# A change to a kernel

A Trainium2 kernel in Tile for eight cores. Each change is traced through the code before it is run; then its result is given, and at the end why.

## The inputs

From the reference program:

~~~python
D_MODEL = 1024
BATCH = 1
SEQ = 256
DEPTH = 2
CHUNK = 64
MEM_LEN = 256
D_MIX = D_MODEL
D_POOL = D_MIX // 4
D_SCONV = (D_MIX - D_POOL) // 2
D_CONF = D_MIX - D_POOL - D_SCONV
POOL_WINDOWS = (2, 4, 8, 16)
N_POOL_GROUPS = len(POOL_WINDOWS)
POOL_GROUP = D_POOL // N_POOL_GROUPS
SCONV_WIDTH = 3
CONF_WIDTH = 31
SPLITS = (D_POOL, D_POOL + D_SCONV, D_POOL + 2 * D_SCONV, D_POOL + 3 * D_SCONV,
          D_POOL + 3 * D_SCONV + D_CONF)
D_IN = D_POOL + 3 * D_SCONV + 2 * D_CONF
N_MEM_HEADS = 4
MEM_HEAD_DIM = D_MODEL // N_MEM_HEADS
D_FF = 2816
N_EXPERTS = 8
TOP_K = 2
D_FF_EXPERT = 3584
N_DENSE = (DEPTH + 1) // 2
N_MOE = DEPTH // 2
EPS = 1e-6
kernel_name = "hybrid_pool_sconv_conformer_moe_trunk"
_drawn_inputs = setup_float32
def setup_float32(seed: int = 0) -> dict:
    key = jax.random.key(0)
    ks = jax.random.split(key, 32)
    def nrm(k, shape, scale):
        return jax.random.normal(k, shape, dtype=jnp.float32) * scale
    def gain(k, shape):
        return 1.0 + 0.1 * jax.random.normal(k, shape, dtype=jnp.float32)
    L = DEPTH
    return {
        'x': nrm(ks[0], (BATCH, SEQ, D_MODEL), 1.0),
        'mem': nrm(ks[1], (BATCH, MEM_LEN, D_MODEL), 1.0),
        'mix_norm_g': gain(ks[2], (L, D_MODEL)),
        'w_in': nrm(ks[3], (L, D_MODEL, D_IN), D_MODEL ** -0.5),
        'pool_w': nrm(ks[4], (L, N_POOL_GROUPS, POOL_GROUP, POOL_GROUP), POOL_GROUP ** -0.5),
        'pool_scale': gain(ks[5], (L, D_POOL)),
        'sconv_w': nrm(ks[6], (L, SCONV_WIDTH, D_SCONV), SCONV_WIDTH ** -0.5),
        'conf_w': nrm(ks[7], (L, CONF_WIDTH, D_CONF), CONF_WIDTH ** -0.5),
        'conf_b': nrm(ks[8], (L, D_CONF), 0.02),
        'conf_ln_g': gain(ks[9], (L, D_CONF)),
        'conf_ln_b': nrm(ks[10], (L, D_CONF), 0.02),
        'group_norm_g': gain(ks[11], (L, D_MIX)),
        'w_out': nrm(ks[12], (L, D_MIX, D_MODEL), D_MIX ** -0.5),
        'mem_norm_g': gain(ks[13], (D_MODEL,)),
        'w_mem_kv': nrm(ks[14], (D_MODEL, 2 * D_MODEL), D_MODEL ** -0.5),
        'xattn_norm_g': gain(ks[15], (L, D_MODEL)),
        'w_q': nrm(ks[16], (L, D_MODEL, D_MODEL), D_MODEL ** -0.5),
        'w_o': nrm(ks[17], (L, D_MODEL, D_MODEL), D_MODEL ** -0.5),
        'ffn_norm_g': gain(ks[18], (L, D_MODEL)),
        'w_gu_dense': nrm(ks[19], (N_DENSE, D_MODEL, 2 * D_FF), D_MODEL ** -0.5),
        'w_down_dense': nrm(ks[20], (N_DENSE, D_FF, D_MODEL), D_FF ** -0.5),
        'w_router': nrm(ks[21], (N_MOE, D_MODEL, N_EXPERTS), D_MODEL ** -0.5),
        'w_gu_moe': nrm(ks[22], (N_MOE, N_EXPERTS, D_MODEL, 2 * D_FF_EXPERT), D_MODEL ** -0.5),
        'w_down_moe': nrm(ks[23], (N_MOE, N_EXPERTS, D_FF_EXPERT, D_MODEL), D_FF_EXPERT ** -0.5),
        'final_norm_g': gain(ks[24], (D_MODEL,)),
    }
def setup_float32(seed=0):
    import zlib
    import numpy as np
    out = dict(_drawn_inputs(seed))
    spreads = {}
    factors = {'xattn_norm_g': 2.779}
    for name, (base, spread) in spreads.items():
        noise = np.random.default_rng([zlib.crc32(name.encode()), seed]).standard_normal(out[name].shape)
        drawn = base * np.exp(spread * noise) if base else spread * noise
        out[name] = __import__('jax').numpy.asarray(drawn.astype(out[name].dtype))
    for name, factor in factors.items():
        out[name] = (out[name] * factor).astype(out[name].dtype)
    return out
def setup_inputs():
    return {k: jnp.asarray(v).astype(jnp.bfloat16) for k, v in setup_float32(0).items()}
~~~

## The kernel

This version passes the check below. Parts that the changes do not touch are left out, as marked.

~~~python
import contextlib
import numpy as np
import concourse.bass as bass
import concourse.tile as tile
from concourse import mybir
BF = mybir.dt.bfloat16
F32 = mybir.dt.float32
ACT = mybir.ActivationFunctionType
ALU = mybir.AluOpType
AX = mybir.AxisListType
G8 = [list(range(8))]
M8 = ("core_a", "core_b", "hbm")
EPS = 1e-6
D, T = 1024, 256
FF = 2816
FE = 3584
KB = 1024
WINDOW = 6
S_MAIN = 96
S_MORE = ((96, 128), (224, 32))
def input_shard_spec():
    return {
# ... lines 23 to 35 left out
NCB = 128 + 128 + 128 + 256 + 2
def _consts_bf():
    ident = np.eye(128, dtype=np.float32)
    tri = np.triu(np.ones((128, 128), np.float32), 1)
    ones = np.ones((128, 128), np.float32)
    iota = np.tile(np.arange(256, dtype=np.float32)[None, :], (128, 1))
    ind1 = np.zeros((128, 2), np.float32)
    ind1[64:96, 0] = 1.0
    ind1[0:48, 1] = 1.0
    return np.concatenate([ident, tri, ones, iota, ind1], axis=1)
def _pool_mats():
    m = np.zeros((4, 128, 2, 256), np.float32)
    for g, w in enumerate((2, 4, 8, 16)):
        a = np.zeros((256, 256), np.float32)
        for t in range(256):
            lo = max(0, t - w + 1)
            a[lo:t + 1, t] = 1.0 / min(t + 1, w)
            a[t, t] -= 1.0
        m[g] = a.reshape(2, 128, 256).transpose(1, 0, 2)
    return m
def kernel(tc, ins, outs):
    import ml_dtypes
# ... lines 58 to 61 left out
    ET = mybir.EngineType
    with tc.sbuf_pool(name="pp", bufs=1) as pp, tc.sbuf_pool(name="big", bufs=1) as big, \
            tc.psum_pool(name="ps", bufs=5) as psp, \
            tc.manual_schedule(engines={ET.PE, ET.Activation, ET.DVE}), contextlib.ExitStack() as stack:
        V, A, PE, P_ = nc.vector, nc.scalar, nc.tensor, nc.gpsimd
        tt, stt, ts = V.tensor_tensor, V.scalar_tensor_tensor, V.tensor_scalar
        act, mm = A.activation, PE.matmul
        def ps(shape, dt=F32, name="ps"):
            return psp.tile(shape, dt, name=name, tag="ps", bufs=5)
        def pl_(shape, dt=F32, name="pl"):
            return psp.tile(shape, dt, name=name, tag="lg", bufs=2)
        class Region:
            def __init__(self, base, size):
                self.base, self.size, self.cur = base, size, 0
            def reset(self, cur=0):
                self.cur = cur
            def __call__(self, shape, dt, name):
                n = int(np.prod(shape[1:])) * (4 if dt == F32 else 2)
                n = (n + 31) // 32 * 32
                assert self.cur + n <= self.size, (name, self.cur, n, self.size)
                t = big.tile(shape, dt, name=name, offset=self.base + self.cur)
                self.cur += n
                return t
        RA = Region(0, 80 * KB)
        RD = Region(112 * KB, 40 * KB)
        W = Region(152 * KB, 16 * KB)
        A.preload_act_table_set("natural_log_exp_and_others")
        CB = pp.tile([128, NCB], BF, name="CB")
        IDT = pp.tile([128, 128], BF, name="IDT")
        CF = pp.tile([128, 2], F32, name="CF")
        V.memset(CF[:, 0:1], EPS)
        V.memset(CF[:, 1:2], -float(np.log(16.0)))
        ident, tri, ones = IDT[:], CB[:, 128:256], CB[:, 256:384]
        iota, ind1 = CB[:, 384:640], CB[0:96, 640:642]
        epsc = CF[:, 0:1]
        wz = RA([128, 512], BF, "wz")
        V.memset(wz[:], 0.0)
        wmp = psp.tile([128, 512], F32, name="wmp", tag="wm", bufs=1)
        def warm(n, w=None):
            w = CB[:, 128:640] if w is None else w
            for _ in range(n):
                mm(wmp[:], w[:, 0:128], w, start=True, stop=True)
        bulk = []
        def wrow(dst, src):
            i = nc.sync.dma_start(dst, src)
            if len(bulk) >= WINDOW + 8:
                tc.add_manual_dep(i.ins, bulk[-WINDOW].ins.name,
                                  mybir.DependencyInfo(mybir.DependencyClass.Sync, mybir.DependencyReason.DATA),
                                  reason="bounds the bytes queued ahead of an exchange")
            bulk.append(i)
        xt = RA([128, 2, D], BF, "xt")
        for n in range(2):
            wrow(xt[:, n, :], ins["x"][0, n * 128:(n + 1) * 128, :])
        xn = RA([128, 2, D], BF, "xn")
        VR = RA([64, 128], BF, "VR")
        VA = RA([8, 128], BF, "VA")
        CW = RA([62, 384], BF, "CW")
        CFB = [R([1, 384], BF, f"CFB{l}") for l, R in ((0, RA), (1, RD))]
        A.dma_start(IDT[:], cstb[:, 0:128])
        A.dma_start(CW[:], ins["conf_w"][:, :, :].rearrange("l k c -> (l k) c"))
        V.memset(VR[:], 0.0)
        hpad = RA([128, 8, 288], BF, "hpad")
        V.memset(hpad[:, :, 0:32], 0.0)
        xalls = [pp.tile([128, 8, 288], BF, name=f"xall{i}") for i in range(2)]
        for t in xalls:
            V.memset(t[:, :, 0:32], 0.0)
        rx0 = pp.tile([128, 8, 256], BF, name="rx0")
        rx1 = pp.tile([128, 8, 256], BF, name="rx1")
        S8s = [pp.tile([128, 8, 2], F32, name=f"S8{i}") for i in range(2)]
        S16 = pp.tile([128, 8, 4], F32, name="S16")
        yc_all = pp.tile([128, 8, 96], BF, name="yc_all")
        cc = stack.enter_context(tc.collective(
            replica_groups=G8, sems=22,
            shared_outs=[xalls[0][:, :, 32:288], xalls[1][:, :, 32:288], rx0[:], rx1[:], S8s[0][:], S8s[1][:], S16[:], yc_all[:]]))
        sems = list(cc.sems)
        rbp = pp.tile([128, 288], F32, name="rbp")
        V.memset(rbp[:, 0:32], 0.0)
        P_.dma_start(VA[:], ins["mix_norm_g"][0:1, :].rearrange("l (k p) -> (l k) p", p=128))
        P_.dma_start(CB[:, 128:NCB], cstb[:, 128:NCB])
        rows = {}
        nrow = [0]
        def vrow(key, ap, n, c0=0, w=128, eng=None, at=None):
            r = nrow[0] if at is None else at
            (eng or P_).dma_start(VR[r:r + n, c0:c0 + w], ap)
            if at is None:
                rows[key] = r
                nrow[0] += n
        vrow("memg", ins["mem_norm_g"][:].rearrange("(k p) -> k p", p=128), 8)
        vrow("lng", ins["conf_ln_g"][:, :].rearrange("l (k p) -> (l k) p", p=128), 6)
        vrow("lnb", ins["conf_ln_b"][:, :].rearrange("l (k p) -> (l k) p", p=128), 6)
        for l in range(2):
            P_.dma_start(CFB[l][:], ins["conf_b"][l:l + 1, :])
        vrow("xag", ins["xattn_norm_g"][:, :], 2)
        vrow("ffg", ins["ffn_norm_g"][:, :], 2)
        vrow("fing", ins["final_norm_g"][:].rearrange("(o p) -> o p", o=1), 1)
        vrow("scw", ins["sconv_w"][:, :, :].rearrange("l k c -> (l k) c"), 6, 0, 48)
        vrow("psc", ins["pool_scale"][:, :], 2, 64, 32)
# ... lines 159 to 162 left out
        def load_wc(l, R):
            w = ins["w_in"][l, :, :].rearrange("(k p) c -> p k c", p=128)
            Wc[l] = []
            for k2 in range(4):
                t = R([128, 2, 768], BF, f"wc{l}{k2}")
                if l == 0:
                    wrow(t[:], w[:, 2 * k2:2 * k2 + 2, 1408:2176])
                else:
                    for i in range(2):
                        wrow(t[:, i, :], w[:, 2 * k2 + i, 1408:2176])
                Wc[l].append(t)
        def load_wab(l, R):
            w = ins["w_in"][l, :, :].rearrange("(k p) c -> p k c", p=128)
            Wab[l] = R([128, 8, 144], BF, f"wab{l}")
            for i, base in enumerate((256, 640, 1024)):
                wrow(Wab[l][:, :, 48 * i:48 * i + 48], w[:, :, bass.ds(sp_pid * 48 + base, 48)])
            Wp[l] = R([128, 8, 64], BF, f"wp{l}")
            wrow(Wp[l][:], w[:, :, bass.ds((sp_pid // 2) * 64, 64)])
            PW[l] = R([64, 32], BF, f"pw{l}")
            wrow(PW[l][:], ins["pool_w"][l, 0, :, :])
        def load_out(l, R):
            wo = ins["w_out"][l, :, :]
            Woc[l] = R([128, 3, 128], BF, f"woc{l}")
            wrow(Woc[l][:], wo[640:1024, :].rearrange("(k p) c -> p k c", p=128))
            Woab[l] = R([96, 8, 128], BF, f"woab{l}")
            wrow(Woab[l][0:48, :, :], wo[256:640, :].rearrange("(r p) c -> p r c", p=48))
            wrow(Woab[l][64:96, :, :], wo[0:256, :].rearrange("(r p) c -> p r c", p=32))
        def load_attn(l, R):
            Wq[l] = R([128, 8, 256], BF, f"wq{l}")
            for k in range(0, 8, 2):
                wrow(Wq[l][:, k:k + 2, :], ins["w_q"][l, k * 128:(k + 2) * 128, :].rearrange("(k p) c -> p k c", p=128))
            Wo[l] = R([128, 8, 128], BF, f"wo{l}")
            for k in range(0, 8, 4):
                wrow(Wo[l][:, k:k + 4, :], ins["w_o"][l, k * 128:(k + 4) * 128, :].rearrange("(k p) c -> p k c", p=128))
        load_wc(0, RA)
        sp_pid = nc.sync.partition_id()
        dv_pid = V.partition_id()
        dv_half = V.snap(dv_pid % 2)
        pe_pid = PE.partition_id()
        pe_half = PE.snap((pe_pid % 2) * 128)
        pe_win = PE.snap(pe_pid * 32 + 2)
        load_wab(0, RA)
        xres0 = RA([128, 2, 128], BF, "xres0")
        vrow("mixg1", ins["mix_norm_g"][1:2, bass.ds(sp_pid * 128, 128)], 1, eng=nc.sync)
        vrow("gnab", ins["group_norm_g"][:, bass.ds(sp_pid * 48 + 256, 48)], 2, 0, 48, eng=nc.sync)
        vrow(None, ins["group_norm_g"][:, bass.ds(sp_pid * 32, 32)], 2, 64, 32, eng=nc.sync, at=rows["gnab"])
        wrow(xres0[:], ins["x"][0, :, bass.ds(sp_pid * 128, 128)].rearrange("(n p) d -> p n d", p=128))
        PM = RD([128, 2, 256], BF, "PM")
# ... lines 211 to 236 left out
        wrt = pp.tile([128, 8, 9], BF, name="wrt")
# ... lines 238 to 242 left out
        GW, DW = {}, {}
        SLOT = {0: 5, 1: 6, 2: 0, 3: 1, 4: 2, 5: 3, 6: 4}
        def load_gu(j):
            t = big.tile([128, 2, 8, 512], BF, name=f"gw{j}", offset=SLOT[j] * 16 * KB)
            for b in range(2):
                for k in range(8):
                    wrow(t[:, b, k, :], wgu[:, k, b * FE + j * 512:b * FE + (j + 1) * 512])
            GW[j] = t
        def load_dn(j):
            t = big.tile([128, 4, D], BF, name=f"dw{j}", offset=(112 + 8 * j) * KB)
            for i in range(4):
                for h in range(2):
                    wrow(t[:, i, h * 512:(h + 1) * 512], wdn[:, 4 * j + i, h * 512:(h + 1) * 512])
            DW[j] = t
        load_gu(0)
        load_gu(1)
        def rsqrt(dst, src, n):
            act(dst, src, ACT.Ln, bias=epsc[0:src.shape[0], :], scale=1.0 / n)
            act(dst, dst, ACT.Exp, scale=-0.5)
        def sigmoid_of(dst, src):
            act(dst, src, ACT.Exp, scale=-1.0)
            act(dst, dst, ACT.Ln, bias=1.0)
            act(dst, dst, ACT.Exp, scale=-1.0)
        def send(dst, src, pat, a2a=False):
            sem = sems.pop(0)
            inc = cc.remote_dma_broadcast_einops(dst, src, remote_sem=sem, **{"rearrange" if a2a else "repeat": pat})
            return sem, inc, dst
        def recv(*tokens):
            for sem, inc, dst in tokens:
                cc.wait_inc(sem, inc, acquire=[dst])
        def rms_stats(src, o):
            ss = pp.tile([128, 2], F32, name="ss", bufs=2)
            act(o[:, 0, :], src[:, 0, :], ACT.Square, accum_out=ss[:, 0:1])
            stt(o[:, 1, :], src[:, 1, :], 1.0, src[:, 1, :], ALU.mult, ALU.mult, accum_out=ss[:, 1:2])
            rr = pp.tile([128, 2], F32, name="rr", bufs=2)
            rsqrt(rr[:], ss[:], D)
            return rr
        def transpose_gain(src, dst_fn, gfn, k2):
            p = ps([128, 2, 256], BF)
            for kk in range(2):
                for n in range(2):
                    k = 2 * k2 + kk
                    PE.transpose(p[:, kk, n * 128:(n + 1) * 128], src[:, n, k * 128:(k + 1) * 128], ident)
            ts(dst_fn(2 * k2), p[:, 0, :], gfn(2 * k2), None, ALU.mult)
            act(dst_fn(2 * k2 + 1), p[:, 1, :], ACT.Copy, scale=gfn(2 * k2 + 1))
        VT = pp.tile([128, 64], F32, name="VT")
        def vec(key, i=0, n=1):
            return VT[:, rows[key] + i:rows[key] + i + n]
        warm(6, wz[:])
        rr0 = rms_stats(xt, xn)
        g0 = pp.tile([128, 8], F32, name="g0")
        p0 = ps([128, 8], BF)
        PE.transpose(p0[:], VA[:], ident[0:8, 0:8])
        V.tensor_copy(g0[:], p0[:])
        cw = RD([128, 3, 62], BF, "cw")
        pc = ps([128, 3, 64], BF)
        for ct in range(3):
            PE.transpose(pc[:, ct, 0:62], CW[:, ct * 128:(ct + 1) * 128], ident[0:62, 0:62])
        V.tensor_copy(cw[:], pc[:, :, 0:62])
        warm(4, wz[:])
        for n in range(2):
            ts(xn[:, n, :], xt[:, n, :], rr0[:, n:n + 1], None, ALU.mult)
        for k2 in range(4):
            transpose_gain(xn, lambda k: hpad[:, k, 32:288], lambda k: g0[:, k:k + 1], k2)
# ... lines 307 to 310 left out
        xres = pp.tile([128, T], F32, name="xres")
        xgp = pp.tile([128, T], F32, name="xgp")
        def late_small():
            p = ps([128, 64], BF)
            PE.transpose(p[:], VR[:], ident[0:64, 0:64])
            V.tensor_copy(VT[:], p[:])
            p = ps([128, 256], BF)
            for n in range(2):
                PE.transpose(p[:, n * 128:(n + 1) * 128], xres0[:, n, :], ident)
            V.tensor_copy(xres[:], p[:])
        KT = RD([128, 2, 256], BF, "KT")
        Vm = RD([128, 2, 256], BF, "Vm")
        def mem_pieces():
            mn = big.tile([128, 2, D], BF, name="mn", offset=0)
            mT = big.tile([128, 8, 256], BF, name="mT", offset=4 * KB)
            rm = [None]
            def stats():
                rm[0] = rms_stats(memt, mn)
            def scale():
                for n in range(2):
                    ts(mn[:, n, :], memt[:, n, :], rm[0][:, n:n + 1], None, ALU.mult)
            def tr(k2):
                transpose_gain(mn, lambda k: mT[:, k, :], lambda k: vec("memg", k), k2)
            def kv(j):
                p = ps([128, 256])
                for k in range(8):
                    mm(p[:], wkv[:, k, j * 128:(j + 1) * 128], mT[:, k, :], start=(k == 0), stop=(k == 7))
                V.tensor_copy(KT[:, j, :], p[:])
                p = ps([128, 256])
                for k in range(8):
                    mm(p[:], mT[:, k, j * 128:(j + 1) * 128], wkv[:, k, 256:512], start=(k == 0), stop=(k == 7))
                A.copy(Vm[:, j, :], p[:])
            return stats, scale, tr, kv
        nx = [0]
        def prep_x(gv):
            ts(xgp[:], xres[:], gv, None, ALU.mult)
        def send_x(dp, gv, wn=5):
            xall, S8 = xalls[nx[0] % 2], S8s[nx[0] % 2]
            nx[0] += 1
            xg = pp.tile([128, T], BF, name="xg", tag="xg")
            stt(xg[:], dp, gv, xgp[:], ALU.mult, ALU.add)
            tx = send(xall[:, :, 32:288], xg[:], "R p f -> S p R f")
            tt(xres[:], xres[:], dp, ALU.add)
            sq = pp.tile([128, T], BF, name="sq", tag="sq")
            act(sq[:], xres[:], ACT.Square)
            p = ps([128, 2])
            for n in range(2):
                mm(p[:, n:n + 1], sq[:, n * 128:(n + 1) * 128], ones[:, 0:1], start=True, stop=True)
            s1 = pp.tile([128, 2], F32, name="s1")
            V.tensor_copy(s1[:], p[:])
            recv(tx, send(S8[:], s1[:], "R p f -> S p R f"))
            warm(wn)
            return xall, S8
        def s_sum(S8):
            ss = pp.tile([128, 2], F32, name="ssum2", bufs=2)
            V.tensor_reduce(ss[:], S8[:].rearrange("p r n -> p n r"), AX.X, ALU.add)
            return ss
        def row_bcast(p, cols):
            dgs = pp.tile([128, len(cols), 128], BF, name=f"dgs{len(cols)}")
            for i, c in enumerate(cols):
                ts(dgs[:, i, :], ident, c, None, ALU.mult)
            mm(p, ones, dgs[:].rearrange("p a b -> p (a b)"), start=True, stop=True)
        def r_bcast(ss, dst):
            p = ps([128, 256])
            row_bcast(p[:], [ss[:, 0:1], ss[:, 1:2]])
            rsqrt(dst, p[:], D)
        def mixer(l, h, S8, gnext, mem=None):
            wc, wab, wp, pw = Wc[l], Wab[l], Wp[l], PW[l]
            b3 = lambda a: a.unsqueeze(2).broadcast_to([128, 3, 32])
            zg = ps([128, 3, 64])
            za = ps([128, 3, 64])
            for z, base in ((zg, 384), (za, 0)):
                for ct in range(3):
                    for k in range(8):
                        mm(z[:, ct, 0:62], wc[k // 2][:, k % 2, base + ct * 128:base + (ct + 1) * 128],
                           h[:, k, bass.ds(pe_win, 62)], start=(k == 0), stop=(k == 7))
            sg = W([128, 3, 62], F32, "sg")
            hc = W([128, 3, 62], BF, "hc")
            if l:
                ss = s_sum(S8)
                r_bcast(ss, rbp[:, 32:288])
                rt = pp.tile([128, 2], F32, name="rt", bufs=2)
                rsqrt(rt[:], ss[:], D)
                rwv = rbp[:, bass.ds(dv_pid * 32 + 2, 62)]
                rw = W([128, 62], F32, "rw")
                V.tensor_copy(rw[:], rwv)
                rwb = rw[:].unsqueeze(1).broadcast_to([128, 3, 62])
                tt(sg[:], zg[:, :, 0:62], rwb, ALU.mult)
                ts(sg[:], sg[:], -44.0, None, ALU.max)
                sigmoid_of(sg[:], sg[:])
                zar = W([128, 3, 62], F32, "zar")
                tt(zar[:], za[:, :, 0:62], rwb, ALU.mult)
            else:
                ts(sg[:], zg[:, :, 0:62], -44.0, None, ALU.max)
                sigmoid_of(sg[:], sg[:])
            up = ps([128, 2, 64])
# ... lines 407 to 410 left out
            if l == 0:
                A.copy(ut[:], up[:])
                tt(hc[:], za[:, :, 0:62], sg[:], ALU.mult)
            else:
                for n in range(2):
                    act(ut[:, n, :], up[:, n, :], ACT.Copy, scale=rt[:, n:n + 1])
                tt(hc[:], zar[:], sg[:], ALU.mult)
            zs = {}
            def zsm(i):
                zs[i] = ps([48, 256], name=f"zs{i}")
                for k in range(8):
                    mm(zs[i][:], wab[:, k, 48 * i:48 * i + 48], h[:, k, 32:288], start=(k == 0), stop=(k == 7))
# ... lines 423 to 435 left out
            if l == 0:
                A.copy(gc[:], zs[2][:])
                late_small()
            else:
                tt(gc[:], zs[2][:], rb48, ALU.mult)
                tt(gc[:], gc[:], rb48, ALU.mult)
            plb = W([64, 256], BF, "plb")
            A.copy(plb[:], pl[:])
            ya = ps([96, 256])
            mm(ya[64:96, :], pw[:], plb[:], start=True, stop=True)
            yraw = W([96, 256], F32, "yraw")
            P_.memset(yraw[32:64, :], 0.0)
            act(yraw[64:96, :], ya[64:96, :], ACT.Copy, scale=vec("psc", l)[64:96, :])
            vv = W([48, 258], F32, "vv")
            P_.memset(vv[:, 0:2], 0.0)
            tt(vv[:, 2:258], gc[:], zs[0][:], ALU.mult)
            w3 = [vec("scw", 3 * l + i)[0:48, :] for i in range(3)]
            ts(gc[:], vv[:, 0:256], w3[0], None, ALU.mult)
            stt(gc[:], vv[:, 1:257], w3[1], gc[:], ALU.mult, ALU.add)
            stt(gc[:], vv[:, 2:258], w3[2], gc[:], ALU.mult, ALU.add)
            cp = pl_([128, 3, 32], name="cp")
            for ct in range(3):
                mm(cp[:, ct, :], CFB[l][0:1, ct * 128:(ct + 1) * 128], ones[0:1, 0:32], start=(ct == 0), stop=False, skip_group_check=True)
            for k in range(31):
                mm(cp[:], ident, prod[:, k, :, :], start=False, stop=(k == 30), skip_group_check=True)
            tt(yraw[0:48, :], gc[:], zs[1][:], ALU.mult)
            if l:
                tt(yraw[0:48, :], yraw[0:48, :], rb48, ALU.mult)
            yab = W([96, 256], BF, "yab")
            ts(yab[:], yraw[:], vec("gnab", l)[0:96, :], None, ALU.mult)
            tab = send(rx0[0:96, :, :], yab[:], "R p f -> S p R f")
            cpb = W([128, 3, 32], BF, "cpb")
            act(cpb[:], cp[:], ACT.Copy, scale=-1.0 / 384)
            for i in range(3):
                for ct in range(3):
                    mm(cp[:, i, :], ones, cpb[:, ct, :], start=False, stop=(ct == 2), skip_group_check=True)
            ysq = W([96, 256], BF, "ysq")
            act(ysq[:], yraw[:], ACT.Square)
            cq = W([128, 3, 32], BF, "cq")
            act(cq[:], cp[:], ACT.Square)
            p = ps([128, 2, 2])
            for n in range(2):
                mm(p[:, n, :], ysq[:, n * 128:(n + 1) * 128], ind1, start=True, stop=True)
            s2 = W([128, 2, 2], F32, "s2")
            for i, m in enumerate((256, 384)):
                ts(s2[:, i, :], p[:, :, i], 1.0 / m, None, ALU.mult)
            tS = send(S16[:], s2[:].rearrange("p a b -> p (a b)"), "R p f -> S p R f")
            vp = pl_([128, 2, 3, 32], name="vp")
# ... lines 484 to 518 left out
            rab = pp.tile([128, 2, 256], F32, name="rab", tag="me")
# ... lines 520 to 538 left out
        def attention(l, xall, S8, gnext):
# ... lines 540 to 558 left out
            E = W([128, 256], BF, "E")
            ssum = W([128, 1], F32, "ssum")
            act(E[:], sp_[:], ACT.Exp, bias=nb[:], scale=rsc[:], accum_out=ssum[:])
            warm(2)
            ri = W([128, 1], F32, "ri")
            V.reciprocal(ri[:], ssum[:])
            dgr = W([128, 128], BF, "dgr")
            ts(dgr[:], ident, ri[:], None, ALU.mult)
            pt = ps([128, 2, 128])
            pT = W([128, 2, 128], BF, "pT")
            for j in range(2):
                mm(pt[:, j, :], E[:, j * 128:(j + 1) * 128], dgr[:], start=True, stop=True)
            V.tensor_copy(pT[:, 0, :], pt[:, 0, :])
            A.copy(pT[:, 1, :], pt[:, 1, :])
            op = ps([128, 2, 128])
            for j in range(2):
# ... lines 575 to 577 left out
            V.tensor_copy(oT[:, 0, :], op[:, 0, :])
            A.copy(oT[:, 1, :], op[:, 1, :])
            to = send(rx1[:], oT[:].rearrange("p a b -> p (a b)"), "R p f -> S p R f")
            prep_x(gnext)
            warm(6)
            recv(to)
            ov = rx1[:].rearrange("p (h n) (j t) -> p h n j t", n=2, j=2)
            dp = pl_([128, 256], name="dp")
            for hd in range(4):
                for j in range(2):
                    mm(dp[:].rearrange("p (n t) -> p n t", n=2), Wo[l][:, 2 * hd + j, :], ov[:, hd, :, j, :],
                       start=(hd == 0 and j == 0), stop=(hd == 3 and j == 1))
            return dp
        def reduce_scatter(trs, gnext, n=6):
            prep_x(gnext)
            warm(n)
            recv(trs)
            dp = pl_([128, 256], name="dp")
            for r in range(8):
                mm(dp[:], ident, rx0[:, r, :], start=(r == 0), stop=(r == 7))
            return dp
        def ffn_dense(xall, S8, gnext):
            rb = rbp[:, 32:288]
# ... lines 601 to 603 left out
            PJ = (128, 128, 96)
            def half(b):
                z = [ps([128, 2, 256]), ps([128, 256])]
                z = [z[0][:, 0, :], z[0][:, 1, :], z[1][:]]
                for j in range(3):
                    for k in range(8):
                        mm(z[j][0:PJ[j], :], wgd[:, k, b * 352 + j * 128:b * 352 + j * 128 + PJ[j]], xall[:, k, 32:288], start=(k == 0), stop=(k == 7))
                    if b == 0 and j == 0:
                        r_bcast(s_sum(S8), rb)
                    yield j, PJ[j], z[j]
            for j, M, z in half(0):
                tt(g[0:M, j, :], z[0:M, :], rb[0:M, :], ALU.mult)
                ts(g[0:M, j, :], g[0:M, j, :], -44.0, None, ALU.max)
                sigmoid_of(e[0:M, j, :], g[0:M, j, :])
                tt(g[0:M, j, :], g[0:M, j, :], rb[0:M, :], ALU.mult)
            for j, M, z in half(1):
                tt(g[0:M, j, :], g[0:M, j, :], e[0:M, j, :], ALU.mult)
                tt(actT[0:M, j, :], z[0:M, :], g[0:M, j, :], ALU.mult)
            pt8 = W([128, 8, 256], BF, "pt8")
            warm(4)
            for m in range(8):
                p = ps([128, 256])
                for j in range(3):
                    M = 128 if j < 2 else 96
                    mm(p[:], wdd[0:M, j, m * 128:(m + 1) * 128], actT[0:M, j, :], start=(j == 0), stop=(j == 2))
                if m % 2:
                    A.copy(pt8[:, m, :], p[:])
                else:
                    V.tensor_copy(pt8[:, m, :], p[:])
            return reduce_scatter(send(rx0[:], pt8[:], "R p S f -> S p R f", a2a=True), gnext)
        def moe(xall, S8):
            lp = ps([128, 2, 16])
            for n in range(2):
                for k in range(8):
                    mm(lp[:, n, 0:9], xall[:, k, 32 + n * 128:160 + n * 128], wrt[:, k, :], start=(k == 0), stop=(k == 7))
            tps = []
            for n in range(2):
                p = ps([128, 1024], BF)
                for k in range(8):
                    PE.transpose(p[:, k * 128:(k + 1) * 128], xall[:, k, 32 + n * 128:160 + n * 128], ident)
                tps.append(p)
            rt = pp.tile([128, 2], F32, name="rt", bufs=2)
            rsqrt(rt[:], s_sum(S8)[:], D)
            lg = pp.tile([128, 2, 9], F32, name="lg")
            m8 = pp.tile([128, 2, 8], F32, name="m8")
            msk = W([128, 2], BF, "msk")
            mskf = pp.tile([128, 2], F32, name="mskf")
            for n in range(2):
                ts(lg[:, n, :], lp[:, n, 0:9], rt[:, n:n + 1], None, ALU.mult)
                V.max(m8[:, n, :], lg[:, n, 0:8])
            tt(msk[:], lg[:, :, 8], m8[:, :, 1], ALU.is_ge)
            xtok = W([128, 2, D], BF, "xtok")
            for n in range(2):
                act(xtok[:, n, 512:], tps[n][:, 512:], ACT.Copy, scale=rt[:, n:n + 1])
            pp_ = ps([128, 4])
            mm(pp_[:, 0:1], tri, msk[:, 0:1], start=True, stop=True)
            mm(pp_[:, 1:2], tri, msk[:, 1:2], start=True, stop=False)
            mm(pp_[:, 1:2], ones, msk[:, 0:1], start=False, stop=True)
            tt(mskf[:], lg[:, :, 8], m8[:, :, 1], ALU.is_ge)
            ts(xtok[:, 0, 0:512], tps[0][:, 0:512], rt[:, 0:1], None, ALU.mult)
            pos = pp.tile([128, 2], F32, name="pos")
            V.tensor_copy(pos[:], pp_[:, 0:2])
            cnt = pp.tile([1, 1], mybir.dt.int32, name="cnt")
            S = S_MAIN
            P = pp.tile([128, 2, 128], BF, name="P", tag="P")
            Pg = pp.tile([128, 2, 128], BF, name="Pg", tag="sq")
            for n in range(2):
                ts(P[:, n, 0:S], iota[:, 0:S], pos[:, n:n + 1], mskf[:, n:n + 1], ALU.is_equal, ALU.mult)
            ts(xtok[:, 1, 0:512], tps[1][:, 0:512], rt[:, 1:2], None, ALU.mult)
            load_dn(5)
            load_dn(6)
            hg = pp.tile([128, 8, 128], BF, name="hg", tag="hg")
            for k4 in range(2):
                p = ps([128, 4, S])
                for kk in range(4):
                    k = 4 * k4 + kk
                    for n in range(2):
                        mm(p[:, kk, :], xtok[:, n, k * 128:(k + 1) * 128], P[:, n, 0:S], start=(n == 0), stop=(n == 1))
                if k4:
                    A.copy(hg[:, 4 * k4:4 * k4 + 4, 0:S], p[:])
                else:
                    V.tensor_copy(hg[:, 4 * k4:4 * k4 + 4, 0:S], p[:])
            cp_ = ps([1, 1])
            for n in range(2):
                mm(cp_[:], ones[:, 0:1], msk[:, n:n + 1], start=(n == 0), stop=(n == 1))
            V.tensor_copy(cnt[:], cp_[:])
            ee = pp.tile([128, 2, 2], F32, name="ee")
            tt(ee[:, :, 0], m8[:, :, 1], m8[:, :, 0], ALU.subtract)
            tt(ee[:, :, 1], lg[:, :, 8], m8[:, :, 0], ALU.subtract)
            act(ee[:], ee[:], ACT.Exp)
            gate = pp.tile([128, 2], F32, name="gate")
            ts(gate[:], ee[:, :, 0], 1.0, None, ALU.add)
            V.reciprocal(gate[:], gate[:])
            tt(gate[:], gate[:], mskf[:], ALU.mult)
            tt(gate[:], gate[:], ee[:, :, 1], ALU.mult)
            for n in range(2):
                ts(Pg[:, n, 0:S], iota[:, 0:S], pos[:, n:n + 1], gate[:, n:n + 1], ALU.is_equal, ALU.mult)
            PgT = pp.tile([128, 2, 128], BF, name="PgT", tag="xg")
            acts = [pp.tile([128, 4, 96], BF, name=f"act{j}") for j in range(7)]
            pt8 = rx1
            def gate_up(hgt, S, mid=None):
                for j in range(7):
                    gp = ps([128, 4, S])
                    up = ps([128, 4, S])
                    for b, z in ((0, gp), (1, up)):
                        for i4 in range(4):
                            for k in range(8):
                                mm(z[:, i4, :], GW[j][:, b, k, i4 * 128:(i4 + 1) * 128], hgt[:, k, 0:S], start=(k == 0), stop=(k == 7))
                    g = pp.tile([128, 4, 96], BF, name="mg")
                    ts(g[:, :, 0:S], gp[:], -44.0, None, ALU.max)
                    e = pp.tile([128, 4, 128], F32, name="me", tag="me")
                    sigmoid_of(e[:, :, 0:S], g[:, :, 0:S])
                    tt(g[:, :, 0:S], up[:], g[:, :, 0:S], ALU.mult)
                    tt(acts[j][:, :, 0:S], g[:, :, 0:S], e[:, :, 0:S], ALU.mult)
                    if j == 1 and mid:
                        mid()
            def gate_T(S):
                pgt = ps([128, 2, 128], BF)
                for n in range(2):
                    PE.transpose(pgt[0:S, n, :], Pg[:, n, 0:S], ident)
                A.copy(PgT[0:S, :, :], pgt[0:S, :, :])
            def combine(y, S, add):
                for m in range(8):
                    p = ps([128, 256])
                    mm(p[:], y[0:S, m * 128:(m + 1) * 128], PgT[0:S, :, :].rearrange("s n t -> s (n t)"), start=True, stop=True)
                    if add:
                        tt(pt8[:, m, :], pt8[:, m, :], p[:], ALU.add)
                    elif m % 2:
                        A.copy(pt8[:, m, :], p[:])
                    else:
                        V.tensor_copy(pt8[:, m, :], p[:])
            gate_up(hg, S, lambda: gate_T(S))
            yT = pp.tile([128, 8, 128], BF, name="yT", tag="hg")
            y = pp.tile([128, D], BF, name="y", tag="y")
            yp = [pl_([128, 4, S], name=f"yp{h}") for h in range(2)]
            for f in range(28):
                for m in range(8):
                    mm(yp[m // 4][:, m % 4, :], DW[f // 4][:, f % 4, m * 128:(m + 1) * 128], acts[f // 4][:, f % 4, 0:S], start=(f == 0 and m % 4 == 0), stop=(f == 27), skip_group_check=True)
            n_tok = nc.values_load(cnt[0:1, 0:1], engines=(ET.PE, ET.Activation, ET.DVE), min_val=0, max_val=256)
            V.tensor_copy(yT[:, 0:4, 0:S], yp[0][:])
            A.copy(yT[:, 4:8, 0:S], yp[1][:])
            yq = ps([128, D], BF)
            for m in range(8):
                PE.transpose(yq[0:S, m * 128:(m + 1) * 128], yT[:, m, 0:S], ident)
            V.tensor_copy(y[0:S, 0:512], yq[0:S, 0:512])
            A.copy(y[0:S, 512:], yq[0:S, 512:])
            combine(y, S, False)
            def more():
                buf = yc_all[:].rearrange("p a b -> p (a b)")
                xk = buf[:, 0:256].rearrange("p (n d) -> p n d", n=2)
                aT = buf[:, 256:768].rearrange("p (i s) -> p i s", i=4)
                for s0, w in S_MORE:
                    for n in range(2):
                        ts(P[:, n, 0:w], iota[:, s0:s0 + w], pos[:, n:n + 1], mskf[:, n:n + 1], ALU.is_equal, ALU.mult)
                        ts(Pg[:, n, 0:w], iota[:, s0:s0 + w], pos[:, n:n + 1], gate[:, n:n + 1], ALU.is_equal, ALU.mult)
                    gate_T(w)
                    for k in range(8):
                        p = ps([128, 2, 128], BF)
                        for n in range(2):
                            PE.transpose(p[:, n, :], xall[:, k, 32 + n * 128:160 + n * 128], ident)
                        for n in range(2):
                            ts(xk[:, n, :], p[:, n, :], rt[:, n:n + 1], None, ALU.mult)
                        p = ps([128, 128])
                        for n in range(2):
                            mm(p[:, 0:w], xk[:, n, :], P[:, n, 0:w], start=(n == 0), stop=(n == 1))
                        V.tensor_copy(yT[:, k, 0:w], p[:, 0:w])
                    yp = [pl_([128, 512], name=f"yp{h}") for h in range(2)]
                    for j in range(7):
                        z = [ps([128, 512]) for _ in range(2)]
                        for b in range(2):
                            for k in range(8):
                                mm(z[b][0:w, :], yT[:, k, 0:w], GW[j][:, b, k, :], start=(k == 0), stop=(k == 7))
                        g = y[0:w, 0:512]
                        ts(g, z[0][0:w, :], -44.0, None, ALU.max)
                        e = pp.tile([128, 512], F32, name="me", tag="me")
                        sigmoid_of(e[0:w, :], g)
                        tt(g, z[1][0:w, :], g, ALU.mult)
                        tt(g, g, e[0:w, :], ALU.mult)
                        p = ps([128, 4, 128], BF)
                        for i in range(4):
                            PE.transpose(p[:, i, 0:w], y[0:w, i * 128:(i + 1) * 128], ident[0:w, 0:w])
                        V.tensor_copy(aT[:, :, 0:w], p[:, :, 0:w])
                        for i in range(4):
                            for h in range(2):
                                mm(yp[h][0:w, :], aT[:, i, 0:w], DW[j][:, i, h * 512:(h + 1) * 512],
                                   start=(j == 0 and i == 0), stop=(j == 6 and i == 3))
                    for h in range(2):
                        V.tensor_copy(y[0:w, h * 512:(h + 1) * 512], yp[h][0:w, :])
                    combine(y, w, True)
            with tc.If(n_tok > S, preferred_fallthrough_block=False):
                more()
            return send(rx0[:], pt8[:], "R p S f -> S p R f", a2a=True)
        mem = mem_pieces()
        dp = mixer(0, hpad, None, vec("xag", 0), mem)
        xall, S8 = send_x(dp[:], vec("xag", 0), 0)
        mem[3](1)
        for j in (2, 3, 4):
            load_gu(j)
        W.reset()
        dp = attention(0, xall, S8, vec("ffg", 0))
        xall, S8 = send_x(dp[:], vec("ffg", 0))
        load_gu(5)
        W.reset()
        dp = ffn_dense(xall, S8, vec("mixg1"))
        load_gu(6)
        xall, S8 = send_x(dp[:], vec("mixg1"))
        W.reset()
        dp = mixer(1, xall, S8, vec("xag", 1))
        xall, S8 = send_x(dp[:], vec("xag", 1))
        W.reset()
        dp = attention(1, xall, S8, vec("ffg", 1))
        for j in range(5):
            load_dn(j)
        xall, S8 = send_x(dp[:], vec("ffg", 1))
        W.reset()
        dp = reduce_scatter(moe(xall, S8), vec("fing"), 2)
        xall, S8 = send_x(dp[:], vec("fing"), 4)
        tps = []
        for n in range(2):
            p = ps([128, 1024], BF)
            for k in range(8):
                PE.transpose(p[:, k * 128:(k + 1) * 128], xall[:, k, 32 + n * 128:160 + n * 128], ident)
            tps.append(p)
        rt = pp.tile([128, 2], F32, name="rt", bufs=2)
        rsqrt(rt[:], s_sum(S8)[:], D)
        for n in range(2):
            ot = pp.tile([128, 1024], BF, name=f"ot{n}", tag=("y", "hg")[n])
            act(ot[:, 512:], tps[n][:, 512:], ACT.Copy, scale=rt[:, n:n + 1])
            ts(ot[:, 0:512], tps[n][:, 0:512], rt[:, n:n + 1], None, ALU.mult)
            nc.sync.dma_start(out[0, n * 128:(n + 1) * 128, :], ot[:])
~~~

## The check

Each version is built for the chip and then run in the instruction-level simulator with its race detector on. The run must end, and the outputs must be finite and agree with the reference within bounds. A version can fail by a data race, a semaphore race, a deadlock, NaN or inf, wrong values, a read of memory that it has not written, or a refusal by the build. The simulator fills memory that was never written with NaN and refuses most reads of bytes that still belong to an earlier tile. Tile gives a tile its slot at its first write; tiles of one tag take their slots in the order in which the code first writes them, while other ready work may be reordered; a deadlock over slots is found when the kernel is built.

## Change 1, to the kernel above

~~~diff
--- before.py
+++ after.py
@@ -131,7 +131,7 @@
         S16 = pp.tile([128, 8, 4], F32, name="S16")
         yc_all = pp.tile([128, 8, 96], BF, name="yc_all")
         cc = stack.enter_context(tc.collective(
-            replica_groups=G8, sems=22,
+            replica_groups=G8, sems=25,
             shared_outs=[xalls[0][:, :, 32:288], xalls[1][:, :, 32:288], rx0[:], rx1[:], S8s[0][:], S8s[1][:], S16[:], yc_all[:]]))
         sems = list(cc.sems)
         rbp = pp.tile([128, 288], F32, name="rbp")
@@ -683,10 +683,15 @@
                     A.copy(hg[:, 4 * k4:4 * k4 + 4, 0:S], p[:])
                 else:
                     V.tensor_copy(hg[:, 4 * k4:4 * k4 + 4, 0:S], p[:])
-            cp_ = ps([1, 1])
-            for n in range(2):
-                mm(cp_[:], ones[:, 0:1], msk[:, n:n + 1], start=(n == 0), stop=(n == 1))
-            V.tensor_copy(cnt[:], cp_[:])
+            msk8 = pp.tile([128, 2, 8], BF, name="msk8")
+            for n in range(2):
+                ts(msk8[:, n, :], lg[:, n, 0:8], m8[:, n, 1:2], None, ALU.is_ge)
+            cp_ = ps([1, 8])
+            for n in range(2):
+                mm(cp_[:], ones[:, 0:1], msk8[:, n, :], start=(n == 0), stop=(n == 1))
+            cmx = pp.tile([1, 1], F32, name="cmx")
+            V.tensor_reduce(cmx[:], cp_[:], AX.X, ALU.max)
+            V.tensor_copy(cnt[:], cmx[:])
             ee = pp.tile([128, 2, 2], F32, name="ee")
             tt(ee[:, :, 0], m8[:, :, 1], m8[:, :, 0], ALU.subtract)
             tt(ee[:, :, 1], lg[:, :, 8], m8[:, :, 0], ALU.subtract)
@@ -739,15 +744,16 @@
             for f in range(28):
                 for m in range(8):
                     mm(yp[m // 4][:, m % 4, :], DW[f // 4][:, f % 4, m * 128:(m + 1) * 128], acts[f // 4][:, f % 4, 0:S], start=(f == 0 and m % 4 == 0), stop=(f == 27), skip_group_check=True)
-            n_tok = nc.values_load(cnt[0:1, 0:1], engines=(ET.PE, ET.Activation, ET.DVE), min_val=0, max_val=256)
-            V.tensor_copy(yT[:, 0:4, 0:S], yp[0][:])
-            A.copy(yT[:, 4:8, 0:S], yp[1][:])
-            yq = ps([128, D], BF)
-            for m in range(8):
-                PE.transpose(yq[0:S, m * 128:(m + 1) * 128], yT[:, m, 0:S], ident)
-            V.tensor_copy(y[0:S, 0:512], yq[0:S, 0:512])
-            A.copy(y[0:S, 512:], yq[0:S, 512:])
-            combine(y, S, False)
+            n_tok = nc.values_load(cnt[0:1, 0:1], min_val=0, max_val=256)
+            def main():
+                V.tensor_copy(yT[:, 0:4, 0:S], yp[0][:])
+                A.copy(yT[:, 4:8, 0:S], yp[1][:])
+                yq = ps([128, D], BF)
+                for m in range(8):
+                    PE.transpose(yq[0:S, m * 128:(m + 1) * 128], yT[:, m, 0:S], ident)
+                V.tensor_copy(y[0:S, 0:512], yq[0:S, 0:512])
+                A.copy(y[0:S, 512:], yq[0:S, 512:])
+                combine(y, S, False)
             def more():
                 buf = yc_all[:].rearrange("p a b -> p (a b)")
                 xk = buf[:, 0:256].rearrange("p (n d) -> p n d", n=2)
@@ -790,9 +796,31 @@
                     for h in range(2):
                         V.tensor_copy(y[0:w, h * 512:(h + 1) * 512], yp[h][0:w, :])
                     combine(y, w, True)
-            with tc.If(n_tok > S, preferred_fallthrough_block=False):
+            with tc.If(n_tok <= S, preferred_fallthrough_block=True) as fits:
+                main()
+                finish(pt8)
+            nx[0] -= 1
+            with fits.Else():
+                main()
                 more()
-            return send(rx0[:], pt8[:], "R p S f -> S p R f", a2a=True)
+                finish(pt8)
+        def finish(pt8):
+            gv = vec("fing")
+            dp = reduce_scatter(send(rx0[:], pt8[:], "R p S f -> S p R f", a2a=True), gv)
+            xall, S8 = send_x(dp[:], gv, 4)
+            tps = []
+            for n in range(2):
+                p = ps([128, 1024], BF)
+                for k in range(8):
+                    PE.transpose(p[:, k * 128:(k + 1) * 128], xall[:, k, 32 + n * 128:160 + n * 128], ident)
+                tps.append(p)
+            rt = pp.tile([128, 2], F32, name="rt", bufs=2)
+            rsqrt(rt[:], s_sum(S8)[:], D)
+            for n in range(2):
+                ot = rx1[:, 4 * n:4 * n + 4, :].rearrange("p a b -> p (a b)")
+                act(ot[:, 512:], tps[n][:, 512:], ACT.Copy, scale=rt[:, n:n + 1])
+                ts(ot[:, 0:512], tps[n][:, 0:512], rt[:, n:n + 1], None, ALU.mult)
+                nc.sync.dma_start(out[0, n * 128:(n + 1) * 128, :], ot)
         mem = mem_pieces()
         dp = mixer(0, hpad, None, vec("xag", 0), mem)
         xall, S8 = send_x(dp[:], vec("xag", 0), 0)
@@ -816,18 +844,4 @@
             load_dn(j)
         xall, S8 = send_x(dp[:], vec("ffg", 1))
         W.reset()
-        dp = reduce_scatter(moe(xall, S8), vec("fing"), 2)
-        xall, S8 = send_x(dp[:], vec("fing"), 4)
-        tps = []
-        for n in range(2):
-            p = ps([128, 1024], BF)
-            for k in range(8):
-                PE.transpose(p[:, k * 128:(k + 1) * 128], xall[:, k, 32 + n * 128:160 + n * 128], ident)
-            tps.append(p)
-        rt = pp.tile([128, 2], F32, name="rt", bufs=2)
-        rsqrt(rt[:], s_sum(S8)[:], D)
-        for n in range(2):
-            ot = pp.tile([128, 1024], BF, name=f"ot{n}", tag=("y", "hg")[n])
-            act(ot[:, 512:], tps[n][:, 512:], ACT.Copy, scale=rt[:, n:n + 1])
-            ts(ot[:, 0:512], tps[n][:, 0:512], rt[:, n:n + 1], None, ALU.mult)
-            nc.sync.dma_start(out[0, n * 128:(n + 1) * 128, :], ot[:])
+        moe(xall, S8)
~~~

### Trace

1. The diff, hunk by hunk.
 - `sems=22` becomes `sems=25`: the semaphore list.
 - `cp_` grows from [1,1] to [1,8]. New are `msk8` (BF, [128,2,8]) and `cmx` (F32, [1,1]), and `cnt` is now converted from `cmx`.
 - `values_load` loses its `engines=` list. The yp→yT→yq→y→combine code becomes `main()`: `yp` (tag "lg", 2 PSUM slots), `yT` ("hg"), `y` ("y"), `PgT` ("xg").
 - The If becomes If/Else: `main, finish` against `main, more, finish`, with `nx[0] -= 1` between them. `finish` holds the last exchange, `send_x` and the output; `ot` becomes a view of `rx1`.
 - The tail of the program is removed; only `moe(xall, S8)` remains.

2. Are there enough semaphores? `send` pops one per call. In the old program six `send_x` calls take 12, two attentions take 2, `ffn_dense` takes 1 and `moe` takes 1, which is 16. The remaining 6 of 22 are three per mixer: `tab`, `tS`, and one that must lie in the left-out mixer lines, since `yc_all` is a shared output. `finish` is traced twice and takes 3 each time (one for rx0, two in `send_x`). The old tail took 3, so the total is 22 + 3 = 25, and each branch has its own semaphores.

3. Which `xall` does each `finish` use? Before `moe`, `nx[0]` is 5. The If trace uses `xalls[1]` and `S8s[1]` and leaves 6; the decrement gives 5, so the Else trace uses the same buffers. `moe` itself reads `xalls[0]`, so `more()` still finds its input intact. The decrement is plain Python and emits nothing between If and Else.

4. Could cores choose different branches and leave one waiting for ever? The new count is `lg[:, n, 0:8] >= m8[:, n, 1:2]`, summed by `ones` over 128 partitions and both n, then maximised over 8 columns. `lg` comes from the broadcast `xall`, the broadcast `S8`, and `wrt`. The first eight columns serve `V.max` as all experts and column 8 as the core's own. The loading of `wrt` is left out; if all cores hold the eight columns, the maximum is the same on all. Nothing printed splits the cores.

5. Are the new operands legal? `msk8` is 0 or 1 in bf16, exact. The matmul has a [128,1] stationary operand and a [128,8] moving one, giving [1,8] fp32, 32 bytes of one bank; n=0 starts and n=1 stops. `tensor_reduce` has one PSUM input and reduces along the free axis, then `cmx` is cast to int32 in SBUF. The Trainium skill's PSUM page lets VectorE read PSUM and forbids only GpSimd and DMA; neither touches it here. Counts up to 256 fit `max_val=256`. Every byte of `msk8`, `cp_` and `cmx` is written before it is read.

6. Does the output view of `rx1` collide? `pt8 = rx1`, so `ot` overwrites the source of the rx0 exchange. In the code order that source send comes first, and Tile records the write after that read. Remote writes into `rx1` come only from attention, whose last `recv(to)` is earlier. Each `ot` half covers 4 × 256 = 1024 columns and all are written by `act` and `ts` before the DMA.

7. Now the slots in the If branch. After the f loop, `yp[0]` and `yp[1]` occupy both "lg" slots: `name=f"yp{h}"` with `tag="lg", bufs=2`. Their old readers, the two copies to `yT`, stood before the If. They are now in `main()`, which is traced in If and again in Else. A tile's release depends on all its accessors, so the release of `yp[0]` also depends on `V.tensor_copy(yT[:, 0:4, 0:S], yp[0][:])` of the Else trace.
 In the If trace, `finish` calls `reduce_scatter`, which does `dp = pl_([128, 256], name="dp")` and writes it with `mm(dp[:], ident, rx0[:, r, :], ...)`. That first write, r=0, needs an "lg" slot. Both are held until instructions of Else are past, and Else is scheduled after the If block as a discrete unit. Can the Else copy be moved ahead? No: instructions in If/Else cannot be interleaved with those outside, and PE, Activation and DVE are under `manual_schedule`. The first write of `dp` therefore waits on a release that lies behind it.

8. Is that the only such loop? The single-slot SBUF tags answer it.
 - `PgT` has `tag="xg"` in `pp`, bufs=1. It is read by `combine` in If, and by `combine` and written by `gate_T` in Else. `send_x` in the If trace first writes `xg` with the same tag by `stt(xg[:], dp, gv, xgp[:], ...)`. It needs PgT's slot, which is held until Else.
 - `Pg` has `tag="sq"`. In Else `more()` rewrites it and `gate_T` transposes it. The If trace's `act(sq[:], xres[:], ACT.Square)` needs that slot.
 - `yT` ("hg") and `y` ("y") likewise live into Else, but `ot` no longer asks for those tags, so these two close.

9. Did the old order have the same hazard? There, `main` stood before the If, `more()` was the only conditional user, and `dp`, `xg` and `sq` of the tail came after the If closed. All accessors of `yp`, `PgT` and `Pg` preceded the claimants. Inside the old `more()`, its own `yp` followed the last read of the outer one.

10. The remaining places. `rt` has 2 slots: the `moe` one lives into Else, and the If's `finish` can take the other, whose `mixer(1)` user is done. The Else `finish` then takes the one the If freed. The "ps" tag has 5 slots; `lp`, the router's `tps`, `pp_` and `cp_` are read out before the If, and `yq`, the combine tiles and the final `tps` are each confined to one branch. `values_load` without `engines=` gives the register to the other engines too, which the DMAs and sends inside the branches need.

11. Weighing. The semaphores, branch agreement, `xall` choice, operands and `rx1` reuse all close. The slot order does not: `dp` needs an "lg" slot that `yp` keeps until Else, and `xg` and `sq` repeat the pattern. This follows from code order, independent of the token count, and is met first when the schedule is built, before any value is simulated. The forecast is a slot deadlock found at build. The remaining doubt is whether the builder accounts for releases separately in two exclusive branches, which the printed lines do not show.

Verdict before the run: it deadlocks (chance of passing: 20 in 100).

### Result

The version deadlocked.

~~~text
concourse.bass_interp.DeadlockException: Deadlock detected!
Tile dp_2472 (needed by I-2473, InstMatmult from kernel.py::597) is waiting for a slot of tag 'lg' of pool 'ps' (bufs=2); all of that tag's slots are held by yp0_2185, yp1_2186.
If the tiles on a line above must be live at the same time, raise bufs= for their tag or give some of them another tag.
Core 0, ins I-2474, InstMatmult from kernel.py::597 deadlocked waiting for instruction I-2473, InstMatmult from kernel.py::597 to start in instruction I-2474
Core 0, ins I-2475, InstMatmult from kernel.py::597 deadlocked waiting for instruction I-2474, InstMatmult from kernel.py::597 to start in instruction I-2475
Core 0, ins I-2482, InstTensorScalarPtr from kernel.py::351 deadlocked waiting for instruction I-2480, InstMatmult from kernel.py::597 to complete in instruction I-2482
Core 0, ins I-2483, InstRemoteDMABroadcastHostgenTriggerAnt from kernel.py::268 deadlocked waiting for instruction I-2482, InstTensorScalarPtr from kernel.py::351 to complete in instruction I-2483
Core 0, ins I-2484, InstTensorTensor from kernel.py::353 deadlocked waiting fo
~~~

## Trying a fix

Step 7 found it: `dp_2472`, first written by I-2473, needs an `lg` slot while `yp0_2185` and `yp1_2186` await Else's `main()`. Moving `main()` ahead frees both. Step 8's `PgT`/`xg` and `Pg`/`sq` cycles need fresh tiles in `more()`. The message is cut off.

~~~diff
--- before.py
+++ after.py
@@ -756,4 +756,7 @@
                 combine(y, S, False)
             def more():
+                nonlocal Pg, PgT
+                Pg = pp.tile([128, 2, 128], BF, name="Pg", tag="sq")
+                PgT = pp.tile([128, 2, 128], BF, name="PgT", tag="xg")
                 buf = yc_all[:].rearrange("p a b -> p (a b)")
                 xk = buf[:, 0:256].rearrange("p (n d) -> p n d", n=2)
@@ -797,10 +800,9 @@
                         V.tensor_copy(y[0:w, h * 512:(h + 1) * 512], yp[h][0:w, :])
                     combine(y, w, True)
+            main()
             with tc.If(n_tok <= S, preferred_fallthrough_block=True) as fits:
-                main()
                 finish(pt8)
             nx[0] -= 1
             with fits.Else():
-                main()
                 more()
                 finish(pt8)
~~~

The outer `yp`, `Pg` and `PgT` now have their last uses before If, so `dp`, `xg` and `sq` can take their slots. `gate_T` and `combine` see the fresh tiles through `nonlocal`; `more()` writes both before reading them. No tag grows, so no space is added. The remaining risk is a fault hidden by the deadlock, in slot reuse or exchanges across the two arms. A pass is more likely than not. Chance of passing: 72 in 100.

The patched version passed the check.

The pass confirms that the build finds a slot order once `main()` runs ahead of the branch and `more()` writes fresh `Pg` and `PgT`. The patch cures the fault. It gives up one part of the change: `main()` inside both arms. Neither hunk was tested alone, so the run does not prove that the fresh tiles are needed; separate tags for the outer two were another choice. The patched version was not run on a chip.

## Why change 1 failed

The deciding rule is Tile's: a tile's release depends on all of its accessors, and an If or Else arm is scheduled as one discrete unit. A slot whose tile is written before the branch and last accessed in Else is therefore not free anywhere in the If arm, although only one arm executes. Before the change the copies and `combine(y, S, False)` stood ahead of the If, and the tail that claims new slots came after it closed.

On a chip. The build stops while the instructions are being ordered, so no program exists and nothing reaches a chip.

The trace in hindsight. The forecast was right, and step 7 decided it. Step 5 misstates the PSUM page of the Trainium skill: besides GpSimd and DMA, TensorE cannot read PSUM either. No TensorE instruction reads it here, so the step's conclusion stands. Step 10 is sound on `rt`; its list of "ps" tiles leaves some out, such as those of `gate_up`, which end before the If, and those of `more()`, which stay within Else, so its conclusion stands too. The patched version also removes the cycles on `xg` and `sq` that step 8 found, but no run showed them alone. The result bears on the doubt in step 11: the builder did not free the "lg" slots separately for each exclusive arm. Steps 2 and 4 rest partly on left-out lines.

To carry over. When an Else arm uses tiles written before the branch, list those last used there, and check that the If arm never needs more slots of a tag than these tiles leave free. `rt`, with two slots, passes that test; "lg", "xg" and "sq" do not.
